# A change to a kernel

A Trainium2 kernel in raw Bass. Each change is traced through the code before it is run; then its result is given, and at the end why.

## The inputs

From the reference program:

~~~python
D_MODEL = 1024
BATCH = 1
SEQ = 256
DEPTH = 2
DEC_BATCH = 1
DEC_SEQ = 32
PAST_LEN = 512
CHUNK = 64
PLE_DIM = 256
MLA_HEADS = 8
NOPE_DIM = 64
ROPE_DIM = 32
V_DIM = 64
Q_LORA = 384
KV_LORA = 256
ROPE_THETA = 10000.0
Q_BLOCK = 128
ATTN_SCALE = (NOPE_DIM + ROPE_DIM) ** -0.5
HG_HEADS = 4
HG_DK = 128
HG_DV = 128
HG_FDIM = HG_HEADS * HG_DK
HG_IDIM = HG_HEADS * HG_DV
HG_BLOCK = 16
N_GROUPS = 4
EXPERTS_PER_GROUP = 8
N_EXPERTS = N_GROUPS * EXPERTS_PER_GROUP
TOP_K = 2
D_EXPERT = 512
MOE_BLOCK = 128
DN_ALPHA = (2 * DEPTH) ** 0.25
DN_BETA = (8 * DEPTH) ** -0.25
EPS = 1e-6
SPLITS = (Q_LORA, KV_LORA, ROPE_DIM, HG_FDIM, HG_FDIM, HG_IDIM, HG_IDIM, D_MODEL, D_MODEL)
D_IN = Q_LORA + KV_LORA + ROPE_DIM + 2 * HG_FDIM + 2 * HG_IDIM + 2 * D_MODEL
kernel_name = 'hybrid_mla_hgrn2_hmoe_stream_step'
~~~

The reference program's inputs, by name, type and shape:

~~~text
x_prompt: float32 [1, 256, 1024]
x_sample: float32 [1, 32, 1024]
p_prompt: float32 [2, 1, 256, 256]
p_sample: float32 [2, 1, 32, 256]
cache_ckv: float32 [2, 1, 512, 256]
cache_krope: float32 [2, 1, 512, 32]
state_hgrn: float32 [2, 1, 4, 128, 128]
ln0_g: float32 [1024]
ln0_b: float32 [1024]
w_in: float32 [2, 1024, 4768]
q_norm: float32 [2, 384]
w_uq: float32 [2, 384, 768]
kv_norm: float32 [2, 256]
w_uk: float32 [2, 256, 8, 64]
w_uv: float32 [2, 256, 8, 64]
hg_lb: float32 [2, 512]
hg_norm: float32 [2, 512]
w_br_a: float32 [2, 512, 1024]
w_br_b: float32 [2, 512, 1024]
w_out: float32 [2, 1024, 1024]
ln1_g: float32 [2, 1024]
ln1_b: float32 [2, 1024]
w_router_group: float32 [2, 1024, 4]
w_router_expert: float32 [2, 1024, 32]
w_e_gate: float32 [2, 32, 1024, 512]
w_e_up: float32 [2, 32, 1024, 512]
w_e_down: float32 [2, 32, 512, 1024]
w_ple: float32 [2, 256, 1024]
w_ple_gate: float32 [2, 1024, 1024]
ln2_g: float32 [2, 1024]
ln2_b: float32 [2, 1024]
~~~

## The kernel

This version passes the check below. Parts that the changes do not touch are left out, as marked.

~~~python
import numpy as np
import concourse.bass as bass
from concourse import mybir
from contextlib import ExitStack
F32 = mybir.dt.float32
I32 = mybir.dt.int32
U32 = mybir.dt.uint32
ALU = mybir.AluOpType
ACT = mybir.ActivationFunctionType
AX = mybir.AxisListType
D = 1024
SEQ, DEC, PAST = 256, 32, 512
DEPTH = 2
CHUNK = 64
HEADS, NOPE, ROPE, VDIM = 8, 64, 32, 64
QK = NOPE + ROPE
QL, KVL = 384, 256
# ... lines 18 to 21 left out
ALPHA = (2 * DEPTH) ** 0.25
# ... lines 23 to 25 left out
P = 128
NT = [128, 128, 32]
T0 = [0, 128, 256]
T = 288
# ... lines 30 to 35 stand in the diff
C_END = C_ROPE + 3 * 64
def constants():
# ... lines 38 to 56 left out
    for i in range(3):
        pos = (np.arange(P) + (T0[i] if i < 2 else PAST)).astype(np.float32)
# ... lines 59 to 62 left out
def mask_rows():
    r = np.zeros((2, 2, SEQ), np.float32)
    for i in range(2):
        r[0, i, 2 * i * CHUNK:(2 * i + 1) * CHUNK] = 1.0
# ... lines 67 to 78 stand in the diff
    out += [("pl",)]
    out += [("pg", j, h) for j in range(2) for h in range(2)]
    return out
PIECES = weight_pieces()
MOE_PIECES = [(w, h, e) for w in ("eg", "eu", "ed") for h in range(2) for e in range(QUAD)]
LAYER_PIECES = len(PIECES) + QUADS * len(MOE_PIECES)
OFF = dict(cq=(0, 384), kv=(384, 672), f=(672, 1184), q=(1184, 1696), i=(1696, 2208), g=(2208, 2720),
# ... lines 86 to 105 stand in the diff
        for h in range(HH):
            if h < HH - 1:
                j += [("E", t, h + 1, b) for b in range(SUM_BANKS[t])]
            j += [("A", t, h, b) for b in range(SUM_BANKS[t])]
# ... lines 110 to 120 stand in the diff
    j += [("pT", t) for t in range(3)]
# ... lines 122 to 140 left out
        for layer in range(DEPTH):
# ... lines 142 to 153 left out
    def number(self, key, g=0):
        return self.at[key][0] + 1 + (g * len(MOE_JOBS) if key[1] == "moe" else 0)
    def bank(self, key):
        return self.at[key][1]
    def uses(self, key, g=0):
        return self.at[key][2] + (g * self.moe_uses[self.at[key][1]] if key[1] == "moe" else 0)
class Steps:
    def __init__(self, eng, sem):
        self.eng, self.sem, self.n, self.per, self.g = eng, sem, 0, 0, None
    def step(self, ins):
        self.n += 1
        ins.then_inc(self.sem, 1)
        self.eng.wait_ge(self.sem, self.n if self.g is None else self.n + self.g * self.per)
    def enter(self, per):
        self.per, self.first = per, self.n
    def leave(self, turns):
        assert self.n - self.first == self.per, (self.n - self.first, self.per)
        self.n, self.g = self.first + turns * self.per, None
def last_use(key):
    name = key[0]
    if name in ("cq", "kv", "f", "q", "i", "g"):
# ... lines 175 to 177 left out
    if name in ("uk", "uv"):
        return ("aTs",)
# ... lines 180 to 185 stand in the diff
          ln0_g, ln0_b, w_in, q_norm, w_uq, kv_norm, w_uk, w_uv, hg_lb, hg_norm,
# ... lines 187 to 191 left out
    with ctx:
        def sb(name, cols, dt=F32):
            return ctx.enter_context(nc.sbuf_tensor(name, [P, cols], dt))
        def sem(name):
            return ctx.enter_context(nc.semaphore(name))
        ring = sb("ring", RING * SLOT)
        cst = sb("cst", C_END)
        x = sb("x_sb", 3 * D)[:, :].rearrange("p (t d) -> p t d", t=3)
        xT = sb("xT", 8 * T)[:, :].rearrange("p (c t) -> p c t", c=8)
        lnw = sb("lnw", 2 * D)[:, :].rearrange("p (k d) -> p k d", k=2)
# ... lines 202 to 208 left out
        def carve(start, *shape):
            n = int(np.prod(shape))
            assert start + n <= 22112
            a = arena[:, start:start + n]
            if len(shape) == 2:
                return a.rearrange("p (a b) -> p a b", a=shape[0])
            if len(shape) == 3:
                return a.rearrange("p (a b c) -> p a b c", a=shape[0], b=shape[1])
            return a
        cq = carve(0, 3, QL)
# ... lines 219 to 224 left out
        Y = 4320
# ... lines 226 to 228 left out
        ckvT = carve(Y + 3072, 2, T)
# ... lines 230 to 236 left out
        cT = carve(Y, 2, KEYS)
# ... lines 238 to 241 left out
        AT = Z + 1952
        aT = carve(AT, 4, T)
        H = AT + 1152
        lf = carve(H, 3, 512)
        hk = carve(H + 1536, 3, 512)
        hq = carve(H + 3072, 3, 512)
        hv = carve(H + 4608, 3, 512)
        hg = carve(H + 6144, 3, 512)
# ... lines 250 to 257 left out
        oT = carve(10240, 4, T)
# ... lines 259 to 266 stand in the diff
        pT = carve(3840, 2, T)
# ... lines 268 to 283 left out
        extra_w = [carve(13312 + i * SLOT, SLOT) for i in range(QUAD)]
        cst_c = cst[:, :]
# ... lines 286 to 291 stand in the diff
        suf = cst[:, C_SUF:C_SUF + P]
# ... lines 293 to 306 left out
        oss = sm[:, 96:108]
# ... lines 308 to 314 stand in the diff
        consts_in = sem("consts_in")
# ... lines 316 to 345 left out
        att_out = sem("att_out")
# ... lines 347 to 353 stand in the diff
        route_v = sem("route_v")
# ... lines 355 to 370 left out
        def job_done(eng, key, g=0):
            eng.wait_ge(matmuls_done, book.number(key, g))
        def job_read(eng, key, g=0):
            eng.wait_ge(bank_emptied[book.bank(key)], book.uses(key, g) + 1)
# ... lines 375 to 377 left out
        def emptied(ins, key):
            return ins.then_inc(bank_emptied[book.bank(key)], 1)
        def bank(key):
            return banks[book.bank(key)]
        def further_passes(eng, layer, turn, body, each_pass=None):
            eng.wait_ge(counts_out, layer + 1)
            fullest = eng.value_load(counts[0:1, 0:1], min_val=0, max_val=T)
            with eng.If(fullest > CAP):
                with eng.Fori(1, MAX_PASS) as k:
                    if each_pass:
                        each_pass()
                    with eng.Fori(0, QUADS) as g:
                        tokens = eng.value_load(counts[0:1, bass.ds(g + 1, 1)], min_val=0, max_val=T)
                        with eng.If(tokens > k * CAP):
                            body(g, eng.snap(turn))
                            eng.reg_add(turn, turn, 1)
# ... lines 394 to 399 left out
            return b[:, 0:4 * step].rearrange("p (c t) -> p c t", c=4)[:, :, 0:NT[t]]
# ... lines 401 to 407 stand in the diff
            shape[axis] = n
            return a.broadcast_to(shape)
        @block.sync
        def _(sp):
            def wait_used(n, g=0):
                layer, k = divmod(n, LAYER_PIECES)
                if k < len(PIECES):
                    job_done(sp, (layer,) + last_use(PIECES[k]))
                    return
                quad, i = divmod(k - len(PIECES), len(MOE_PIECES))
                w, h, _ = MOE_PIECES[i]
                if h == 0:
                    order = ("eg", "eu", "ed").index(w) + 1
                    sp.wait_ge(halves_used, 3 * (QUADS * layer + quad) + order + g * 3)
# ... lines 422 to 431 stand in the diff
            sp.dma_start(lnw[:, 0, :], ln0_g.partition_broadcast(P)).then_inc(ln0_in, 16)
            sp.dma_start(lnw[:, 1, :], ln0_b.partition_broadcast(P)).then_inc(ln0_in, 16)
            sp.dma_start(ident, consts[:, C_ID:C_ID + P]).then_inc(ident_in, 16)
            for layer in range(DEPTH):
                win = w_in[layer].rearrange("(p c) n -> p c n", c=8)
                for key in PIECES:
                    n = piece_number(layer, key)
                    name = key[0]
                    if n == RING // 2:
                        sp.dma_start(cst_c[:, C_ID + P:C_END], consts[:, C_ID + P:C_END]).then_inc(consts_in, 16)
                    if name in ("cq", "kv", "f", "q", "i", "g"):
                        a, b = OFF[name]
                        load(n, 4, b - a, win[:, 4 * key[1]:4 * key[1] + 4, a:b])
                    elif name in ("ga", "gb"):
# ... lines 446 to 467 left out
                with sp.Fori(0, QUADS - 1) as g:
                    for i, (w, h, e) in enumerate(MOE_PIECES):
                        src = experts[w][bass.ds(g * QUAD + (QUAD + e), 1), :, h, :].rearrange("e p n -> p e n")
                        load(first + len(MOE_PIECES) + i, 1, SLOT, src, g)
        @block.gpsimd
        def _(pool):
# ... lines 474 to 476 left out
            def load_ln(k, g_row, b_row):
                pool.wait_ge(ln_out, 3 * k)
                pool.dma_start(lnw[:, 0, :], g_row.partition_broadcast(P)).then_inc(lnw_in, 16)
                pool.dma_start(lnw[:, 1, :], b_row.partition_broadcast(P)).then_inc(lnw_in, 16)
            for layer in range(DEPTH):
# ... lines 482 to 495 left out
                for t in range(3):
                    job_read(pool, (layer, "kv", t))
                    dst = ckv_p[layer, 0, T0[t]:T0[t] + P, :] if t < 2 else ckv_s[layer, 0]
                    pool.dma_start(dst, ckv[0:NT[t], t, :]).then_inc(stored, 16)
                    pool.wait_ge(kr_out, 3 * layer + t + 1)
                    dst = krope_p[layer, 0, T0[t]:T0[t] + P, :] if t < 2 else krope_s[layer, 0]
                    pool.dma_start(dst, krp[0:NT[t], t, NOPE:QK]).then_inc(stored, 16)
# ... lines 503 to 506 left out
                job_read(pool, (layer, "aTs"))
                pool.memset(state[0][:, :, :], 0.0).then_inc(zeroed, 1)
                pool.dma_start(state[1][:, :, :], state_hgrn[layer, 0].rearrange("h k v -> k h v")).then_inc(state_in, 16)
                for i in range(2):
                    job_read(pool, (layer, "Sn", 1 + i))
                    dst = (state_p if i == 0 else state_s)[layer, 0].rearrange("h k v -> k h v")
                    pool.dma_start(dst, state[i][:, :, :]).then_inc(stored, 16)
                job_read(pool, (layer, "oT", 2))
# ... lines 515 to 521 stand in the diff
            pool.wait_ge(ln_out, 3 * (1 + 2 * DEPTH))
            for t in range(3):
                dst = y_prompt[0, T0[t]:T0[t] + P, :] if t < 2 else y_sample[0]
                pool.dma_start(dst, x[0:NT[t], t, :]).then_inc(stored, 16)
            pool.wait_ge(stored, 16 * (8 * DEPTH + 3))
        @block.tensor
        def _(pe):
            def open_bank(key, g=0):
                if book.at[key][2]:
# ... lines 531 to 538 stand in the diff
                return pe.matmul(out, lhsT, rhs, start=first, stop=last, skip_group_check=True)
            def project(layer, key, tiles, lhs, width, names, blocks=4):
                ns = [piece_number(layer, nm) for nm in names]
                for n in ns:
                    arrived(n)
                for t in tiles:
                    b = open_bank((layer,) + key + (t,))
                    k = 0
                    for n in ns:
                        w = slot(n)[:, 0:blocks * width].rearrange("p (c n) -> p c n", c=blocks)
                        for c in range(blocks):
                            first, last = k == 0, k == blocks * len(ns) - 1
                            tokens = lhs[:, k, T0[t]:T0[t] + NT[t]]
                            if t == 2 and width == 512:
                                for cols, out in cuts(b, t):
                                    ins = mm(out, tokens, w[:, c, cols], first, last)
                            else:
                                ins = mm(b[0:NT[t], 0:width], tokens, w[:, c, :], first, last)
                            k += 1
                    done(ins)
            def transposes(layer, key, parts, wait=None):
                b = open_bank((layer,) + key)
                for a, m, src in parts:
                    ins = pe.transpose(b[0:m, a:a + src.shape[0]], src, ident[0:src.shape[0], 0:src.shape[0]])
                done(ins)
            turn = pe.alloc_register("pe_turn")
            pe.reg_mov(turn, 0)
# ... lines 566 to 568 left out
            for layer in range(DEPTH):
# ... lines 570 to 573 left out
                for t in range(3):
                    for h in range(2):
# ... lines 576 to 582 stand in the diff
                    job_read(pe, (layer, "cq", t))
                    pe.wait_ge(kr_out, 3 * layer + t + 1)
                    n = NT[t]
                    transposes(layer, ("cT", t), [(c * P, P, cq[0:n, t, c:QL:3]) for c in range(3)]
                               + [(3 * P, QK, krp[0:n, t, :])])
# ... lines 588 to 594 stand in the diff
                    n = piece_number(layer, ("uq", h))
                    arrived(n)
                    w = slot(n)[:, 0:1152].rearrange("p (c n) -> p c n", c=3)
                    for t in range(3):
                        b = open_bank((layer, "uq", t, h))
                        for c in range(3):
                            ins = mm(b[0:NT[t], 0:384], cqT[:, c, T0[t]:T0[t] + NT[t]], w[:, c, :], c == 0, c == 2)
# ... lines 602 to 630 left out
                for i in range(2):
                    nkeys = P * (i + 1)
                    per = 512 // nkeys
                    for h in range(2):
                        job_read(pe, (layer, "qT", i, h))
                    for n in range(HEADS // per):
                        b = open_bank((layer, "S", i, n))
                        for k in range(per):
                            h = n * per + k
# ... lines 640 to 646 stand in the diff
                            transposes(layer, ("PT", i, kt, h),
# ... lines 648 to 662 left out
                for k in range(4):
                    transposes(layer, ("cc", k), [(c * P, P, cache[:, k, c:KVL:2]) for c in range(2)] + [(256, QK, krc[:, k, :])])
                combined("i", (2,))
# ... lines 666 to 671 stand in the diff
                b = open_bank((layer, "ql"))
# ... lines 673 to 676 left out
                for k in range(4):
                    job_read(pe, (layer, "cc", k))
                job_read(pe, (layer, "ql"))
                qs = qTs[0:QK, :, :].rearrange("p h q -> p (h q)")
                for r in range(2):
                    b = open_bank((layer, "ss", r))
                    for c in range(2):
                        mm(b[:, 0:PAST], qlatT[:, c, r * P:(r + 1) * P], cT[:, c, 0:PAST], c == 0, False)
                    done(mm(b[:, 0:PAST], qs[:, r * P:(r + 1) * P], kcT[0:QK, 0:PAST], False, True))
                b = open_bank((layer, "ss", 2))
                for r in range(2):
                    for c in range(2):
# ... lines 689 to 695 stand in the diff
                    parts = []
                    for kt in tiles:
# ... lines 698 to 704 stand in the diff
                for c in range(2):
# ... lines 706 to 709 left out
                combined("g", (2,))
                job_read(pe, (layer, "lat"))
                b = open_bank((layer, "aTs"))
# ... lines 713 to 728 left out
                def begin_tile(t):
# ... lines 730 to 732 left out
                    pe.wait_ge(lf_out, 3 * layer + t + 1)
# ... lines 734 to 741 stand in the diff
                    lo = FIRST_LEVEL[t]
# ... lines 743 to 771 left out
                    for h in range(HH):
                        c = slice(h * DK, (h + 1) * DK)
                        mm(b[0:n, c], att[0:n, h, 0:n], hv[0:n, t, c], True, False)
# ... lines 775 to 778 left out
                    for h in range(HH):
                        c = slice(h * DK, (h + 1) * DK)
                        ins = mm(b[:, c], hk[0:n, t, c], hv[0:n, t, c], True, True)
# ... lines 782 to 790 stand in the diff
                    job_read(pe, (layer, "oT", t))
# ... lines 792 to 798 stand in the diff
                    pe.wait_ge(mg_out, 6 * layer + 4 + t)
                    for h in range(2):
                        if t < 2:
                            parts = [((c % 4) * P, P, mg[:, t, c * P:(c + 1) * P]) for c in range(4 * h, 4 * h + 4)]
                        else:
                            parts = [(0, P, mg[:, t, h * P:(h + 1) * P])]
                        transposes(layer, ("mT", t, h), parts)
# ... lines 806 to 808 left out
                for t in range(3):
                    for h in range(2):
                        job_read(pe, (layer, "mT", t, h))
# ... lines 812 to 869 left out
                pe.wait_ge(sel_out, (QUADS + 1) * layer + 1)
# ... lines 871 to 875 left out
                with pe.Fori(0, QUADS) as g:
# ... lines 877 to 892 left out
                    pe.wait_ge(sel_out, (QUADS + 1) * layer + 2 + g)
# ... lines 894 to 965 left out
        def _(act):
# ... lines 967 to 976 left out
            def read_x(key_name, layer, dst):
                for t in range(3):
# ... lines 979 to 981 left out
                    src = transposed(bank(key), t, key_name == "mT")
                    emptied(act.copy(dst[:, 0:4, T0[t]:T0[t] + n], src), key)
            turn = act.alloc_register("act_turn")
# ... lines 985 to 987 left out
            for layer in range(DEPTH):
# ... lines 989 to 1008 left out
                if layer == 1:
                    act.wait_ge(lb_v, 1)
                    step(act.activation(one_mlb, ln_lb, ACT.Sigmoid, scale=-1.0))
# ... lines 1012 to 1014 left out
                    for t in range(3):
                        act.wait_ge(f_gap, t + 1)
                        w = fw[0:NT[t], t, :]
# ... lines 1018 to 1036 stand in the diff
                        job_done(act, key)
                        emptied(act.copy(q[0:NT[t], t, 384 * h:384 * h + 384], bank(key)[0:NT[t], 0:384]), key)
                for t in range(2):
                    key = (layer, "V", t)
                    job_done(act, key)
                    emptied(act.copy(val[:, t, :], bank(key)[:, :]), key)
                for t in range(2):
                    key = (layer, "qT", t, 0)
                    job_done(act, key)
                    src = bank(key)[0:QK, :].rearrange("p (h t) -> p h t", h=4)
                    emptied(act.copy(qT[0:QK, 0:4, T0[t]:T0[t] + P], src), key)
                key = (layer, "qTs")
                job_done(act, key)
                emptied(act.copy(qTs[0:QK, :, :], bank(key)[0:QK, 0:256].rearrange("p (h t) -> p h t", h=HEADS)), key)
                for i in range(2):
                    nkeys = P * (i + 1)
                    per = 512 // nkeys
                    for n in range(HEADS // per):
                        key = (layer, "S", i, n)
                        act.wait_ge(nmax, 8 * layer + 2 * i + n + 1)
                        for k in range(per):
                            h = n * per + k
# ... lines 1059 to 1065 stand in the diff
                        emptied(act.copy(probT[:, kt, 0:4, :], bank(key)[:, :].rearrange("p (h t) -> p h t", h=4)), key)
                    key = (layer, "aT", i)
                    job_done(act, key)
                    emptied(act.copy(aT[:, :, T0[i]:T0[i] + P], bank(key)[:, :].rearrange("p (c t) -> p c t", c=4)), key)
                for k in range(4):
                    key = (layer, "cc", k)
                    job_done(act, key)
                    b = bank(key)
# ... lines 1074 to 1079 stand in the diff
                new = bank((layer, "ss", 2))
                for r in range(2):
                    key = (layer, "ss", r)
# ... lines 1083 to 1086 left out
                                         bias=nb[:, r:r + 1], scale=SCALE, accum_out=psum_[:, 2 * r + 1:2 * r + 2])
                    if r == 0:
# ... lines 1089 to 1095 stand in the diff
                    if i == 0:
                        ins = act.copy(probT_s[:, 0:2, :], bank(key)[:, :].rearrange("p (k t) -> p k t", k=2))
# ... lines 1098 to 1108 stand in the diff
                def decays(t, h):
# ... lines 1110 to 1118 left out
                def begin_tile(t):
# ... lines 1120 to 1122 left out
                    emptied(act.copy(hqT[:, :, 0:n], bank(key)[:, :].rearrange("p (h t) -> p h t", h=HH)[:, :, 0:n]), key)
                    decays(t, 0)
                begin_tile(0)
                for t in range(3):
                    n = NT[t]
                    key = (layer, "suf", t)
                    job_done(act, key)
# ... lines 1130 to 1135 stand in the diff
                        c = slice(h * DK, (h + 1) * DK)
# ... lines 1137 to 1139 left out
                    o4 = oss[0:n, 4 * t:4 * t + 4]
# ... lines 1141 to 1164 stand in the diff
                    job_done(act, key)
                    src = bank(key)[:, 0:256].rearrange("p (c t) -> p c t", c=2)[:, :, 0:NT[t]]
                    emptied(act.copy(pT[:, :, T0[t]:T0[t] + NT[t]], src), key)
                layer_norm(1 + 2 * layer, (0, 1))
                for j in range(2):
                    for t in range(3):
                        w = held(t)
                        key = (layer, "pl", j, t)
                        job_done(act, key)
                        emptied(act.copy(pgate[:, t, w * j:w * j + w], bank(key)[:, 0:w]), key)
                    if j == 0:
                        layer_norm(1 + 2 * layer, (2,))
                read_x("t1", layer, xT)
# ... lines 1178 to 1210 left out
                def more(g, n):
                    for r in range(6):
                        act.wait_ge(more_matmuls, n * 9 + 1 + (0, 2, 3, 4, 5, 7)[r])
                        for e in range(QUAD):
                            src = experts[r // 2][bass.ds(g * QUAD + e, 1), :, r % 2, :].rearrange("e p n -> p (e n)")
                            act.dma_start(extra_w[e], src).then_inc(more_weights, 16)
                        if r == 2:
                            act.activation(eh[:, :], banks[3][:, :], ACT.Silu).then_inc(more_gated, 1)
# ... lines 1219 to 1227 left out
        def _(dve):
            steps = Steps(dve, vec_step)
            step = steps.step
            def layer_norm(k, t, src):
# ... lines 1232 to 1241 left out
                dve.tensor_tensor(xt, xt, lnw[0:n, 1, :], ALU.add).then_inc(ln_out, 1)
            def read_x(key_name, layer, dst):
                for t in range(3):
# ... lines 1245 to 1247 left out
                    src = transposed(bank(key), t, key_name == "mT")
# ... lines 1249 to 1257 left out
            turn = dve.alloc_register("dve_turn")
# ... lines 1259 to 1264 left out
            for layer in range(DEPTH):
# ... lines 1266 to 1290 left out
                for t in range(3):
# ... lines 1292 to 1302 left out
                    else:
                        dve.tensor_tensor(kt, kt, one_mlb[0:n, :], ALU.mult).then_inc(hk_out, 1)
# ... lines 1305 to 1340 left out
                for i in range(2):
                    nkeys = P * (i + 1)
                    per = 512 // nkeys
                    for n in range(HEADS // per):
# ... lines 1345 to 1348 left out
                        dve.tensor_scalar(nb[:, hs], mx[:, hs], -SCALE, None, ALU.mult).then_inc(nmax, 1)
                    for n in range(HEADS // per):
# ... lines 1351 to 1354 left out
                        dve.tensor_tensor(pr, pr, bcast(prec[:, hs], 2, nkeys), ALU.mult).then_inc(prob_out, 1)
# ... lines 1356 to 1365 left out
                for r in range(2):
# ... lines 1367 to 1370 left out
                    dve.tensor_scalar(nb[:, r:r + 1], mx[:, 2 * r:2 * r + 1], -SCALE, None, ALU.mult).then_inc(nmax, 1)
                for r in range(2):
# ... lines 1373 to 1380 left out
                    dve.tensor_scalar(pr, pr, prec[:, r:r + 1], None, ALU.mult).then_inc(prob_s_out, 1)
# ... lines 1382 to 1384 left out
                def products(t, h):
# ... lines 1386 to 1395 left out
                    dve.tensor_tensor(qo, d[:, 0:nl, :], bcast(hqT[:, h, 0:n], 1, nl), ALU.mult).then_inc(qh_out, 1)
                    dve.tensor_tensor(ko, d[:, 0:nl, :], bcast(hkT[:, h, 0:n], 1, nl), ALU.mult).then_inc(kh_out, 1)
# ... lines 1398 to 1406 left out
                for t in range(3):
# ... lines 1408 to 1412 left out
                    dve.tensor_tensor(hk[0:n, t, :], hk[0:n, t, :], osb[0:n, :], ALU.mult).then_inc(ksuf_out, 1)
                    for h in range(HH):
# ... lines 1415 to 1418 left out
                        for k in range(nbk):
# ... lines 1420 to 1424 left out
                            src = bank(key)[0:n, 0:nn * n].rearrange("p (l t) -> p l t", l=nn)
                            emptied(dve.tensor_tensor(a[0:n, ls, :], src, m, ALU.mult), key)
# ... lines 1427 to 1433 left out
                    for h in range(HH):
                        c = slice(h * DK, (h + 1) * DK)
                        ins = dve.scalar_tensor_tensor(osb[0:n, c], bank(key)[0:n, c], oss[0:n, 4 * t + h:4 * t + h + 1],
# ... lines 1437 to 1443 stand in the diff
                    if t == 0:
# ... lines 1445 to 1448 left out
                    for h in range(HH):
                        c = slice(h * DK, (h + 1) * DK)
                        ins = dve.scalar_tensor_tensor(st[:, h, :], st[:, h, :], bend[:, 4 * t + h:4 * t + h + 1],
                                                       bank(key)[:, c], ALU.mult, ALU.add)
                    emptied(ins, key)
                    job_read(dve, key)
# ... lines 1455 to 1476 stand in the diff
                        dve.tensor_tensor(part, part, other, ALU.add).then_inc(mg_out, 1)
                read_x("mT", layer, mT)
                for j in range(2):
                    for t in range(3):
                        key = (layer, "wo", j, t)
                        job_done(dve, key)
                        for cols, src in cuts(bank(key), t):
                            xt = x[0:NT[t], t, 512 * j + cols.start:512 * j + cols.stop]
                            ins = dve.scalar_tensor_tensor(xt, xt, ALPHA, src, ALU.mult, ALU.add)
# ... lines 1486 to 1490 left out
                for t in range(3):
# ... lines 1492 to 1513 left out
                    dve.tensor_scalar(r[:, 42:43], r[:, 24:25], -1.0, None, ALU.mult).then_inc(route_e, 1)
# ... lines 1515 to 1596 left out
                def more(g, n):
# ... lines 1598 to 1605 left out
                    dve.tensor_tensor(hid[:, :], eh[:, :], banks[4][:, :], ALU.mult).then_inc(more_read, 1)
# ... lines 1607 to 1645 left out
~~~

## The check

Each version is built for the chip and then run in the instruction-level simulator with its race detector on. The run must end, and the outputs must be finite and agree with the reference within bounds. A version can fail by a data race, a semaphore race, a deadlock, NaN or inf, wrong values, a read of memory that it has not written, or a refusal by the build. The simulator fills memory that was never written with NaN and refuses most reads of bytes that still belong to an earlier tile.

## Change 1, to the kernel above

~~~diff
--- before.py
+++ after.py
@@ -30,6 +30,7 @@
 KEYS = PAST + DEC
 LEVELS = 7
 RING, SLOT = 8, 2048
+EXTRA = 4
 QUAD, QUADS, CAP = 4, EXPERTS // 4, 32
 MAX_PASS = -(-T // CAP)
 C_ID, C_LEV, C_SUF, C_MASK, C_TRI, C_ONE, C_IOTA, C_ROPE = np.cumsum([0, 128, 1024, 128, 1024, 128, 128, 32]).tolist()
@@ -67,12 +68,13 @@
         r[1, i, (2 * i + 1) * CHUNK:(2 * i + 2) * CHUNK] = -BIG
     return r
 SUM_BANKS = [2, 2, 1]
+EARLY_GATES = [[("ga", 0, 1)], [("gb", 0, 0)], [("gb", 0, 2), ("gb", 0, 1)]]
 FIRST_LEVEL = [0, 0, 2]
 def weight_pieces():
     out = []
-    out += [(name, h) for name in ("cq", "kv", "f", "q") for h in range(2)]
+    out += [(name, h) for name in ("cq", "kv", "f", "q", "i") for h in range(2)]
     out += [("uq", 0), ("uq", 1), ("uk", 0), ("uv", 0)]
-    out += [(name, h) for name in ("i", "g") for h in range(2)]
+    out += [("g", 0), ("g", 1)]
     for j in range(2):
         out += [("ga", j, 0), ("ga", j, 1), ("gb", j, 0), ("gb", j, 1), ("bra", j), ("brb", j)]
     out += [("wo", j, h) for j in range(2) for h in range(2)]
@@ -86,20 +88,19 @@
            ga=(2720, 3744), gb=(3744, 4768))
 def tensor_jobs():
     j = [("tx", t, h) for t in range(3) for h in range(2)]
-    for name in ("cq", "kv", "f"):
+    for name in ("cq", "kv", "f", "q"):
         j += [(name, t) for t in range(3)]
-    j += [("cT", t) for t in range(3)] + [("kvT", t) for t in range(3)]
-    j += [("q", t) for t in range(3)]
+    j += [("cT", t) for t in range(3)] + [("kvT", t) for t in range(3)] + [("i", 0)]
     j += [("uq", t, h) for h in range(2) for t in range(3)]
     j += [("kT", i) for i in range(4)] + [("V", t) for t in range(2)]
     j += [("qT", t, h) for t in range(2) for h in range(2)] + [("qTs",)]
     for i in range(2):
-        j += [("S", i, n) for n in range(2 + 2 * i)] + [("i", i)]
+        j += [("S", i, n) for n in range(2 + 2 * i)] + [("i", 1) if i == 0 else ("g", 0)]
         j += [("PT", i, kt, h) for kt in range(i + 1) for h in range(2)]
         j += [("aT", i)]
-    j += [("cc", k) for k in range(4)] + [("i", 2)] + [("wuT", i) for i in range(4)] + [("ql",)]
-    j += [("ss", 0), ("ss", 1), ("ss", 2), ("g", 0)] + [("PTs", i) for i in range(3)]
-    j += [("g", 1), ("lat",), ("g", 2), ("aTs",)]
+    j += [("cc", k) for k in range(4)] + [("i", 2)] + [("wuT", i) for i in range(4)] + [("g", 1), ("ql",)]
+    j += [("ss", 0), ("ss", 1), ("ss", 2), ("ga", 0, 0)] + [("PTs", i) for i in range(3)]
+    j += [("ga", 0, 2), ("lat",), ("g", 2), ("aTs",)]
     j += [("hq", 0), ("hk", 0), ("E", 0, 0, 0), ("E", 0, 0, 1)]
     for t in range(3):
         j += [("suf", t)]
@@ -110,11 +111,7 @@
         j += [("o", t), ("Sn", t)]
         if t < 2:
             j += [("hq", t + 1), ("hk", t + 1)] + [("E", t + 1, 0, b) for b in range(SUM_BANKS[t + 1])]
-        j += [("ga", 0, t)]
-        if t == 2:
-            j += [("gb", 0, 0)]
-        j += [("oT", t)]
-    j += [("gb", 0, 1), ("gb", 0, 2)]
+        j += EARLY_GATES[t] + [("oT", t)]
     j += [(w, 0, t) for w in ("bra", "brb") for t in range(3)]
     j += [(w, 1, t) for w in ("ga", "gb", "bra", "brb") for t in range(3)]
     j += [("mT", t, h) for t in range(3) for h in range(2)]
@@ -180,6 +177,22 @@
     if name == "pl":
         return ("pl", 1, 2)
     return (name, key[1], 2)
+def place_pieces():
+    slots, fills, before = [], [], []
+    count, last = [0] * (RING + EXTRA), [None] * (RING + EXTRA)
+    for layer in range(DEPTH):
+        start = len(PIECES) * layer
+        order = [(start + k) % RING for k in range(len(PIECES))]
+        turn = list(range(RING, RING + EXTRA)) + [(start + len(PIECES) + k) % RING for k in range(RING)]
+        order += turn * (QUADS * len(MOE_PIECES) // len(turn))
+        for i in order:
+            slots.append(i)
+            fills.append(count[i])
+            before.append(last[i])
+            count[i] += 1
+            last[i] = len(slots) - 1
+    return slots, fills, before
+SLOT_OF, FILLS, BEFORE = place_pieces()
 def piece_number(layer, key):
     return layer * LAYER_PIECES + PIECES.index(key)
 def build(nc, x_prompt, x_sample, p_prompt, p_sample, cache_ckv, cache_krope, state_hgrn,
@@ -259,8 +272,11 @@
         state = [carve(11392, HH, DK), carve(11904, HH, DK)]
         att = carve(12416, HH, 128)
         mg = carve(H, 3, D)
-        gate_a = [lnw.rearrange("p k d -> p (k d)")[:, 0:1536].rearrange("p (t n) -> p t n", t=3), carve(H + 3072, 3, 512)]
-        gate_b = carve(H + 4608, 3, 512)
+        early = lnw.rearrange("p k d -> p (k d)")
+        gate_a = [[early[:, 0:512], early[:, 512:1024], early[:, 1024:1536]]]
+        gate_a += [[carve(H + 3072 + 512 * t, 512) for t in range(3)]]
+        gate_b = [[early[:, 1536:2048], None, early[:, 1536 - P:1536]]]
+        gate_b += [[carve(H + 4608 + 512 * t, 512) for t in range(3)]]
         mT = xT
         acc = carve(0, 3, D)
         pin = carve(3072, 3, PLE)
@@ -286,6 +302,7 @@
         counts = sb("counts", 16, I32)
         rtmp = sb('rtmp', HEADS * 64)[:, :].rearrange('p (h c) -> p h c', h=HEADS)
         lbtmp = rtmp[:, :, :].rearrange('p h c -> p (h c)')
+        gate_b[0][1] = lbtmp
         ident = cst[:, C_ID:C_ID + P]
         levs = cst[:, C_LEV:C_LEV + 1024].rearrange("p (l t) -> p l t", l=8)
         maskc = cst[:, C_MASK:C_MASK + 1024].rearrange("p (l t) -> p l t", l=8)
@@ -308,7 +325,7 @@
         mvs = sm[:, 108:114]
         bend = sm[:, 116:128]
         banks = [ctx.enter_context(nc.psum_tensor(f"bank{b}", [P, 512], F32)) for b in range(BANKS)]
-        ring_full = [sem(f"ring_full{i}") for i in range(RING)]
+        ring_full = [sem(f"ring_full{i}") for i in range(RING + EXTRA)]
         halves_used = sem("halves_used")
         matmuls_done = sem("matmuls_done")
         bank_emptied = [sem(f"bank_emptied{b}") for b in range(BANKS)]
@@ -347,7 +364,8 @@
         ksuf_out = sem("ksuf_out")
         o_sq = sem("o_sq")
         o_out = sem("o_out")
-        first_gate = sem("first_gate")
+        early_gates = sem("early_gates")
+        out_gates = sem("out_gates")
         mg_out = sem("mg_out")
         x_mix = sem("x_mix")
         route_e = sem("route_e")
@@ -401,7 +419,8 @@
         def held(t):
             return 512 if t < 2 else P
         def slot(n):
-            return ring[:, (n % RING) * SLOT:(n % RING + 1) * SLOT]
+            i = SLOT_OF[n]
+            return ring[:, i * SLOT:(i + 1) * SLOT] if i < RING else extra_w[i - RING]
         def bcast(ap, axis, n):
             a = ap.unsqueeze(axis)
             shape = list(a.shape)
@@ -422,10 +441,12 @@
                 else:
                     job_done(sp, (layer, "moe") + dict(eg=("G",), eu=("U",), ed=("Y", 1))[w], g + quad)
             def load(n, c, cols, src, g=0):
-                if n >= RING:
-                    wait_used(n - RING, g)
+                if SLOT_OF[n] >= RING and n % LAYER_PIECES < len(PIECES) + EXTRA:
+                    job_done(sp, (n // LAYER_PIECES, "mT", 2, 1))
+                elif BEFORE[n] is not None:
+                    wait_used(BEFORE[n], g)
                 dst = slot(n)[:, 0:c * cols].rearrange("p (c n) -> p c n", c=c)
-                sp.dma_start(dst, src).then_inc(ring_full[n % RING], 16)
+                sp.dma_start(dst, src).then_inc(ring_full[SLOT_OF[n]], 16)
             for t in range(3):
                 src = x_prompt[0, T0[t]:T0[t] + P, :] if t < 2 else x_sample[0]
                 sp.dma_start(x[0:NT[t], t, :], src).then_inc(x_in, 16)
@@ -515,7 +536,7 @@
                 for t in range(3):
                     src = p_prompt[layer, 0, T0[t]:T0[t] + P, :] if t < 2 else p_sample[layer, 0]
                     pool.dma_start(pin[0:NT[t], t, :], src).then_inc(ple_in, 16)
-                job_read(pool, (layer, "bra", 0, 2))
+                job_read(pool, (layer, "brb", 0, 2))
                 load_ln(1 + 2 * layer, ln1_g[layer], ln1_b[layer])
                 load_ln(2 + 2 * layer, ln2_g[layer], ln2_b[layer])
                 pool.wait_ge(stored, 16 * 8 * (layer + 1))
@@ -531,8 +552,8 @@
                     pe.wait_ge(bank_emptied[book.bank(key)], book.uses(key, g))
                 return bank(key)
             def arrived(n, g=0):
-                per = len(MOE_PIECES) // RING
-                pe.wait_ge(ring_full[n % RING], 16 * (n // RING + 1) + g * (16 * per))
+                per = len(MOE_PIECES) // (RING + EXTRA)
+                pe.wait_ge(ring_full[SLOT_OF[n]], 16 * (FILLS[n] + 1) + g * (16 * per))
             def done(ins, n=1):
                 return ins.then_inc(matmuls_done, n)
             def mm(out, lhsT, rhs, first, last):
@@ -576,7 +597,9 @@
                         job_read(pe, (layer, "tx", t, h))
                 def combined(name, tiles=range(3)):
                     project(layer, (name,), tiles, xT, OFF[name][1] - OFF[name][0], [(name, 0), (name, 1)])
-                for name in ("cq", "kv", "f"):
+                def gate(name, j, tiles):
+                    project(layer, (name, j), tiles, xT, 512, [(name, j, 0), (name, j, 1)])
+                for name in ("cq", "kv", "f", "q"):
                     combined(name)
                 pe.wait_ge(consts_in, 16)
                 for t in range(3):
@@ -588,7 +611,7 @@
                 for t in range(3):
                     job_read(pe, (layer, "kv", t))
                     transposes(layer, ("kvT", t), [(c * P, P, ckv[0:NT[t], t, c:KVL:2]) for c in range(2)])
-                combined("q")
+                combined("i", (0,))
                 for t in range(3):
                     job_read(pe, (layer, "cT", t))
                 for h in range(2):
@@ -640,7 +663,7 @@
                             ins = mm(b[:, k * nkeys:(k + 1) * nkeys], qT[0:QK + 2, h, T0[i]:T0[i] + P],
                                      kT[0:QK + 2, h, 0:nkeys], True, True)
                         done(ins)
-                    combined("i", (i,))
+                    combined(*(("i", (1,)) if i == 0 else ("g", (0,))))
                     pe.wait_ge(prob_out, 6 * layer + (2 if i == 0 else 6))
                     for kt in range(i + 1):
                         for h in range(2):
@@ -666,6 +689,7 @@
                 for i in range(4):
                     transposes(layer, ("wuT", i), [((2 * (h % 2) + c) * P, NOPE, wk[:, c, h * NOPE:(h + 1) * NOPE])
                                                    for h in (2 * i, 2 * i + 1) for c in range(2)])
+                combined("g", (1,))
                 for i in range(4):
                     job_read(pe, (layer, "wuT", i))
                 job_read(pe, (layer, "qTs"))
@@ -689,7 +713,7 @@
                         mm(b[:, r * DEC:(r + 1) * DEC], qlatT[:, c, r * P:(r + 1) * P], ckvT[:, c, T0[2]:T], c == 0, False)
                     ins = mm(b[:, r * DEC:(r + 1) * DEC], qs[:, r * P:(r + 1) * P], kcT[0:QK, PAST:KEYS], False, True)
                 done(ins)
-                combined("g", (0,))
+                gate("ga", 0, (0,))
                 pe.wait_ge(prob_s_out, 2 * (layer + 1))
                 for i in range(3):
                     tiles = (2 * i, 2 * i + 1) if i < 2 else (4,)
@@ -698,7 +722,7 @@
                         n = min(P, KEYS - kt * P)
                         parts += [((kt % 2) * 256 + r * P, n, prob_s[:, r, kt * P:kt * P + n]) for r in range(2)]
                     transposes(layer, ("PTs", i), parts)
-                combined("g", (1,))
+                gate("ga", 0, (2,))
                 for i in range(3):
                     job_read(pe, (layer, "PTs", i))
                 b = open_bank((layer, "lat"))
@@ -734,8 +758,6 @@
                     transposes(layer, ("hq", t), [(h * P, DK, hq[0:n, t, h * DK:(h + 1) * DK]) for h in range(HH)])
                     transposes(layer, ("hk", t), [(h * P, DK, hk[0:n, t, h * DK:(h + 1) * DK]) for h in range(HH)])
                     sums(t, 0)
-                def gate(name, j, tiles):
-                    project(layer, (name, j), tiles, xT, 512, [(name, j, 0), (name, j, 1)])
                 begin_tile(0)
                 for t in range(3):
                     n = NT[t]
@@ -782,9 +804,8 @@
                     done(ins)
                     if t < 2:
                         begin_tile(t + 1)
-                    gate("ga", 0, (t,))
-                    if t == 2:
-                        gate("gb", 0, (0,))
+                    for name, j, k in EARLY_GATES[t]:
+                        gate(name, j, (k,))
                     pe.wait_ge(o_out, 3 * layer + t + 1)
                     transposes(layer, ("oT", t), [(h * P, P, osb[0:n, h * DK:(h + 1) * DK]) for h in range(HH)])
                 for t in range(3):
@@ -792,7 +813,7 @@
                 for j in range(2):
                     if j == 1:
                         gate("ga", 1, range(3))
-                    gate("gb", j, range(3) if j else (1, 2))
+                        gate("gb", 1, range(3))
                     project(layer, ("bra", j), range(3), aT, 512, [("bra", j)])
                     project(layer, ("brb", j), range(3), oT, 512, [("brb", j)])
                 for t in range(3):
@@ -1018,19 +1039,24 @@
                         step(act.activation(w, w, ACT.Abs))
                         step(act.activation(w, w, ACT.Exp, scale=-1.0))
                         act.activation(w, w, ACT.Ln, bias=1.0).then_inc(f_add, 1)
-                for t in range(3):
-                    key = (layer, "kvT", t)
-                    job_done(act, key)
-                    src = bank(key)[:, 0:256].rearrange("p (c t) -> p c t", c=2)[:, :, 0:NT[t]]
-                    emptied(act.copy(ckvT[:, :, T0[t]:T0[t] + NT[t]], src), key)
                 def projected(name, dst, t, func):
                     key = (layer, name, t)
                     job_done(act, key)
                     for cols, z in cuts(bank(key), t):
                         ins = act.activation(dst[0:NT[t], t, cols], z, func)
                     emptied(ins, key)
+                def early_gate(name, t):
+                    key, w = (layer, name, 0, t), held(t)
+                    job_done(act, key)
+                    emptied(act.copy(dict(ga=gate_a, gb=gate_b)[name][0][t][:, 0:w], bank(key)[:, 0:w]), key)
                 for t in range(3):
                     projected("q", hq, t, ACT.Silu)
+                for t in range(3):
+                    key = (layer, "kvT", t)
+                    job_done(act, key)
+                    src = bank(key)[:, 0:256].rearrange("p (c t) -> p c t", c=2)[:, :, 0:NT[t]]
+                    emptied(act.copy(ckvT[:, :, T0[t]:T0[t] + NT[t]], src), key)
+                projected("i", hv, 0, ACT.Copy)
                 for h in range(2):
                     for t in range(3):
                         key = (layer, "uq", t, h)
@@ -1059,7 +1085,7 @@
                             ins = act.activation(prob[:, h, 0:nkeys], bank(key)[:, k * nkeys:(k + 1) * nkeys], ACT.Exp,
                                                  bias=nb[:, h:h + 1], scale=SCALE, accum_out=psum_[:, h:h + 1])
                         emptied(ins, key)
-                    projected("i", hv, i, ACT.Copy)
+                    projected(*(("i", hv, 1) if i == 0 else ("g", hg, 0)), ACT.Copy)
                     for kt in range(i + 1):
                         key = (layer, "PT", i, kt, 0)
                         job_done(act, key)
@@ -1074,6 +1100,7 @@
                     act.copy(cT[:, :, k * P:(k + 1) * P], b[:, 0:256].rearrange("p (c t) -> p c t", c=2))
                     emptied(act.copy(kcT[0:QK, k * P:(k + 1) * P], b[0:QK, 256:384]), key)
                 projected("i", hv, 2, ACT.Copy)
+                projected("g", hg, 1, ACT.Copy)
                 key = (layer, "ql")
                 job_done(act, key)
                 emptied(act.copy(qlatT[:, :, :], bank(key)[:, :].rearrange("p (c t) -> p c t", c=2)), key)
@@ -1089,7 +1116,7 @@
                         ins.then_inc(smax_s, 1)
                     else:
                         emptied(ins, (layer, "ss", 2))
-                projected("g", hg, 0, ACT.Silu)
+                early_gate("ga", 0)
                 for i in (0, 2):
                     key = (layer, "PTs", i)
                     job_done(act, key)
@@ -1098,11 +1125,11 @@
                     else:
                         ins = act.copy(probT_s[0:DEC, 4, :], bank(key)[0:DEC, 0:256])
                     emptied(ins, key)
-                projected("g", hg, 1, ACT.Silu)
+                early_gate("ga", 2)
                 key = (layer, "lat")
                 job_done(act, key)
                 emptied(act.copy(latT[:, :, :], bank(key)[:, :].rearrange("p (c t) -> p c t", c=2)), key)
-                projected("g", hg, 2, ACT.Silu)
+                projected("g", hg, 2, ACT.Copy)
                 key = (layer, "aTs")
                 job_done(act, key)
                 emptied(act.copy(aT[:, :, T0[2]:T], bank(key)[:, 0:128].rearrange("p (c t) -> p c t", c=4)), key)
@@ -1130,6 +1157,11 @@
                     emptied(act.activation(osb[0:n, :], bank(key)[0:n, :], ACT.Exp), key)
                     for h in range(1, HH):
                         decays(t, h)
+                    if t == 0:
+                        for k in range(3):
+                            z = hg[0:NT[k], k, :]
+                            job_read(act, (layer, "g", k))
+                            act.activation(z, z, ACT.Silu).then_inc(out_gates, 1)
                     key = (layer, "o", t)
                     job_done(act, key)
                     for h in range(HH):
@@ -1141,24 +1173,22 @@
                     rstd(o4, o4, 1.0 / DK, n, o_sq)
                     if t < 2:
                         begin_tile(t + 1)
-                    key = (layer, "ga", 0, t)
-                    job_done(act, key)
-                    emptied(act.copy(gate_a[0][:, t, 0:held(t)], bank(key)[:, 0:held(t)]), key)
+                    for name, _, k in EARLY_GATES[t]:
+                        early_gate(name, k)
                     key = (layer, "oT", t)
                     job_done(act, key)
                     emptied(act.copy(oT[:, :, T0[t]:T0[t] + n], bank(key)[:, :].rearrange("p (h t) -> p h t", h=HH)[:, :, 0:n]), key)
-                for t in range(3):
-                    z = gate_a[0][:, t, 0:held(t)]
-                    job_read(act, (layer, "ga", 0, t))
-                    act.activation(z, z, ACT.Sigmoid).then_inc(first_gate, 1)
-                for j, name, dst in ((0, "gb", gate_b), (1, "ga", gate_a[1]), (1, "gb", gate_b)):
+                for name, dst in (("ga", gate_a), ("gb", gate_b)):
+                    for t in range(3):
+                        z = dst[0][t][:, 0:held(t)]
+                        job_read(act, (layer, name, 0, t))
+                        act.activation(z, z, ACT.Sigmoid).then_inc(early_gates, 1)
+                for name, dst in (("ga", gate_a), ("gb", gate_b)):
                     for t in range(3):
                         w = held(t)
-                        key = (layer, name, j, t)
-                        if j == 1 and name == "gb":
-                            act.wait_ge(mg_out, 6 * layer + t + 1)
+                        key = (layer, name, 1, t)
                         job_done(act, key)
-                        emptied(act.activation(dst[:, t, 0:w], bank(key)[:, 0:w], ACT.Sigmoid), key)
+                        emptied(act.activation(dst[1][t][:, 0:w], bank(key)[:, 0:w], ACT.Sigmoid), key)
                 read_x("mT", layer, mT)
                 for t in range(3):
                     key = (layer, "pT", t)
@@ -1437,7 +1467,7 @@
                                                        hn_row[0:n, c], ALU.mult, ALU.mult)
                     emptied(ins, key)
                     job_read(dve, key)
-                    job_read(dve, (layer, "g", t))
+                    dve.wait_ge(out_gates, 3 * layer + t + 1)
                     dve.tensor_tensor(osb[0:n, :], osb[0:n, :], hg[0:n, t, :], ALU.mult).then_inc(o_out, 1)
                     key = (layer, "Sn", t)
                     job_done(dve, key)
@@ -1455,22 +1485,24 @@
                     if t < 2:
                         job_read(dve, (layer, "hq", t + 1))
                         products(t + 1, 0)
+                def gate_ready(name, j, t):
+                    if j == 0:
+                        dve.wait_ge(early_gates, 6 * layer + ("ga", "gb").index(name) * 3 + t + 1)
+                    else:
+                        job_read(dve, (layer, name, j, t))
                 for j in range(2):
                     for t in range(3):
                         w = held(t)
                         part = mg[:, t, w * j:w * j + w]
                         key = (layer, "bra", j, t)
-                        if j == 0:
-                            dve.wait_ge(first_gate, 3 * layer + t + 1)
-                        else:
-                            job_read(dve, (layer, "ga", j, t))
+                        gate_ready("ga", j, t)
                         job_done(dve, key)
-                        emptied(dve.tensor_tensor(part, gate_a[j][:, t, 0:w], bank(key)[:, 0:w], ALU.mult), key)
+                        emptied(dve.tensor_tensor(part, gate_a[j][t][:, 0:w], bank(key)[:, 0:w], ALU.mult), key)
                     for t in range(3):
                         w = held(t)
-                        part, other = mg[:, t, w * j:w * j + w], gate_b[:, t, 0:w]
+                        part, other = mg[:, t, w * j:w * j + w], gate_b[j][t][:, 0:w]
                         key = (layer, "brb", j, t)
-                        job_read(dve, (layer, "gb", j, t))
+                        gate_ready("gb", j, t)
                         job_done(dve, key)
                         emptied(dve.tensor_tensor(other, other, bank(key)[:, 0:w], ALU.mult), key)
                         job_read(dve, key)
~~~

### Trace

1. The hunks in order.
- `EXTRA = 4`: four more weight slots.
- `EARLY_GATES`, `weight_pieces`: the "i" pieces move ahead of "uq"; job-0 gates get the order ga1 | gb0 | gb2, gb1.
- `tensor_jobs`: q, i, g and ga move earlier; job numbers and banks change.
- `place_pieces`: `SLOT_OF`, `FILLS`, `BEFORE` replace `n % RING`.
- `gate_a`, `gate_b`: the j=0 gates go into `lnw` and `lbtmp`; the j=1 gates stay at H+3072 and H+4608.
- `ring_full` grows to 12 semaphores; `first_gate` becomes `early_gates` and `out_gates`.
- `slot`, `load`, `arrived`: use the new tables; slots 8 to 11 are `extra_w`.
- Pool: `load_ln` waits on brb(0,2), formerly bra(0,2).
- PE: i, g, ga and gb are issued in the new places.
- ACT: same reorder; `early_gate`; Silu of `hg` and Sigmoid of the gates done in place later.
- DVE: waits `out_gates` and `gate_ready`.

2. Do the slot tables stay consistent? `PIECES` has 10 + 4 + 2 + 12 + 4 + 1 + 4 = 37 entries. `MOE_PIECES` has 24, `QUADS` is 8, so a layer has 37 + 192 = 229. Layer 0 dense pieces take slots k % 8, the last being 36 % 8 = 4. Then `turn` = 8, 9, 10, 11, 5, 6, 7, 0, 1, 2, 3, 4, of length 12, repeated 192 / 12 = 16 times. Layer 1 starts at 37 % 8 = 5, which is next in rotation. Each quad fills every slot 24 / 12 = 2 times, and `per = len(MOE_PIECES) // (RING + EXTRA)` = 2 matches the 16 * 2 per turn in `arrived`. Closed.

3. Do loop-carried `BEFORE` values hold? In the `Fori` over g, n is `first + 24 + i`. For i = 0 the previous owner is 12 back, quad 0 piece 12; for i = 12 it is quad 1 piece 0; for i = 23 it is quad 1 piece 11. `wait_used` adds g to each, so the target advances with the turn. Quad 0 pieces 0 to 3 use slots 8 to 11 and wait on `mT(2,1)`. Closed by `elif BEFORE[n] is not None: wait_used(BEFORE[n], g)`.

4. May the extra slots (columns 13312 to 21503 of the arena) be filled after `mT(2,1)`? They can cover `mg`, the j=1 gates and `hg`. PE transposes of `mg` follow `mg_out`, which follows the DVE reads of the gates and `hg`. The Trainium skill's TensorE page states that matmuls complete in program order, so `mT(2,1)` done covers those. The placement of buffers in lines 268 to 283 is left out, so nothing is concluded about them. For the overflow passes, ACT's write waits on `more_matmuls`; the PE half of that is also left out.

5. Is each dense weight slot kept until its last reader? `load` waits with `job_done(sp, (layer,) + last_use(PIECES[k]))`. `last_use` ends in `return (name, key[1], 2)`, unchanged. For ("ga", 0, h) that yields ("ga", 0, 2). Could an omitted branch catch ga? The first printed test lists cq, kv, f, q, i, g; uk and uv return `("aTs",)`; pl is separate. Three lines, 175 to 177, are out: the return of the first test, then an `if` and return. "uq" must have that one, since its keys are (uq, t, h) and the default would name a key that does not exist, (uq, 0, 2). So ga and gb take the default.

6. The new job order for ga, j=0: `("ga", 0, 0)` before PTs, `("ga", 0, 2)` after PTs, and `EARLY_GATES[0] = [("ga", 0, 1)]` after `o` and `Sn` of tile 0. The last reader of the ga pieces is therefore ("ga", 0, 1), numbered well after ("ga", 0, 2). In the passing order the ga jobs ran in tile order 0, 1, 2, so tile 2 was truly last.

7. Who refills that slot, and when? Indices: cq 0-1, kv 2-3, f 4-5, q 6-7, i 8-9, uq 10-11, uk 12, uv 13, g 14-15, ga0 16-17, gb0 18-19, bra0 20, brb0 21, ga1 22-23, gb1 24-25, bra1 26. Piece 24, ("gb", 1, 0), takes slot 24 % 8 = 0, owned by piece 16, ("ga", 0, 0). Piece 25 takes slot 1, owned by 17.

8. What holds the sync queue before piece 24? Piece 20 waits for `aTs` (slot of uk, 12), 21 likewise, 22 and 23 wait for ("g", 2), which precedes `aTs`. Piece 24 waits for ("ga", 0, 2), which also precedes `aTs`. So once `aTs` completes, sync may issue pieces 20 to 25 with no further wait. PE at that point still has to run hq, hk, the E sums, suf, the A jobs, o(0), Sn(0), begin_tile(1), and only then `gate("ga", 0, (1,))`, which reads slots 0 and 1.

9. Does any other wait order that read before the DMA? `arrived(16)` only needs `ring_full[0]` ≥ 16 * (2 + 1) = 48 for the third fill of slot 0; the fourth fill raises it to 64 and the test still passes. It is a lower bound and does not protect the slot. The load is unordered with the PE read, and it is likely to land first, since PE waits on many DVE and ACT steps in between. ga(0,1) would then be multiplied by columns of gb, j=1.

10. gb, j=0: `EARLY_GATES[2]` runs gb(0,2) then gb(0,1), while `last_use` names ("gb", 0, 2). Pieces 26 and 27 reuse slots 2 and 3 of pieces 18 and 19 after gb(0,2), so gb(0,1) is exposed the same way, by one job.

11. Pool and `lnw`: `gate_b[0][2] = early[:, 1536 - P:1536]` is columns 1408 to 1535, inside `lnw[:, 1, :]`. DVE multiplies `other` by the brb bank and signals `emptied`, then waits on itself and reads `other` again in `dve.tensor_tensor(part, part, other, ALU.add)`. Pool waits only on `job_read(pool, (layer, "brb", 0, 2))`; its `ln_out` target 3 * (1 + 2 * layer) was met before this layer's first cq job. The DMA into `lnw[:, 1, :]` may therefore meet that last add. A second unordered pair.

12. Remaining places. gate_a[0][2] uses 1024 to 1151, clear of 1408. gate_b[0][0] uses 1536 to 2047. `early_gates` gives 6 per layer, ga 1-3 and gb 4-6, matching `6 * layer + index * 3 + t + 1`. `out_gates` gives 3 per layer, produced by ACT before it waits for `o(0)`, so DVE's wait is satisfiable. ACT's order q, kvT, i0, uq and g1, ql, ga0, PTs, ga2, lat, g2 follows PE's order apart from kvT after q, where q is also the earlier job. No cycle appears. Bank choice by the book is left out.

13. Ranking. The slot reuse in steps 5 to 9 is met first, in layer 0, and holds on every schedule as a missing order between a DMA write into ring slots 0 and 1 and the matmul reads of ga(0,1). Steps 10 and 11 are later faults of the same kind. Wrong values would follow, but the race detector should report the unordered accesses first. Forecast: failure by a data race.

Verdict before the run: it fails with a data race (chance of passing: 3 in 100).

### Result

The version failed with a data race.

~~~text
RaceCondition: Single-core race (core 0)
READ(ring) without proper synchronization with prior op WRITE(ring) that updates ring_full0 to 64, but this READ only waited on ring_full0 >= 48. The prior op is SDMA packets on HWDGE queue of SP (qSPDynamicHW) engines 0,1,2,3,4,5,6,7,8,9,10,11,12,13,14,15 (#31 on engine 0).
Prior Instruction I-100 :  SP DMACopy wait:S[matmuls_done]>=77 out=[dt.float32@ring_set:[[16384, 128], [512, 4], [1, 512]]] in=[dt.float32@in_w_in_set+4256:[[38144, 128], [4768, 4], [1, 512]]] queue=qSPDynamicHW mode=Copy oob_is_err=True cce_op=AluOpType.bypass single_packet=False ant_dge_precooked=True  update:S[ring_full0]+=16
Current Instruction I-1494 :  PE Matmult wait:S[bank_emptied1]>=13 out=[dt.float32@bank1_set:[[512, 128], [1, 512]]] in=[dt.float32@ring_set:[[16384, 128], [1, 512]], dt.float32@xT_set+128:[[2304, 128], [1, 128]]] start_tensor_calc=True stop_tensor_calc=False tile_size=(128, 128) tile_position=(0, 0) 
~~~

## Trying a fix

Steps 5 to 9 found it: the WRITE raising `ring_full0` to 64 is piece 24, released by `matmuls_done` >= 77, which is ga(0,2); the unprotected READ of `ring`, waiting only on 48, is ga(0,1). The patch also mends steps 10 and 11.

~~~diff
--- before.py
+++ after.py
@@ -177,4 +177,6 @@
     if name == "pl":
         return ("pl", 1, 2)
+    if name in ("ga", "gb") and key[1] == 0:
+        return (name, 0, 1)
     return (name, key[1], 2)
 def place_pieces():
@@ -537,5 +539,5 @@
                     src = p_prompt[layer, 0, T0[t]:T0[t] + P, :] if t < 2 else p_sample[layer, 0]
                     pool.dma_start(pin[0:NT[t], t, :], src).then_inc(ple_in, 16)
-                job_read(pool, (layer, "brb", 0, 2))
+                pool.wait_ge(mg_out, 6 * layer + 3)
                 load_ln(1 + 2 * layer, ln1_g[layer], ln1_b[layer])
                 load_ln(2 + 2 * layer, ln2_g[layer], ln2_b[layer])
~~~

Pieces 24 to 27 now wait for the true last readers, ga(0,1) and gb(0,1), which need only pieces 16 to 19, so no cycle arises. The third `mg_out` of the layer follows every j=0 add, so Pool cannot overwrite `lnw` under them; the DVE reaches it without the new norm rows. The remaining risk is a hidden overlap of early `extra_w` fills or `lbtmp` with buffers in left-out lines. Chance of passing: 80 in 100.

The patched version passed the check.

The run confirms that both waits together leave no reported race and no deadlock, with values within bounds; the patched version was not run on a chip. The patch cures the fault: pieces 24 to 27 and the `lnw` reload are released later, after reads that must come first, and the new job order, slots and buffers of the change all stay. The gb half and the Pool hunk were not tested alone, so they rest on the code.

## Why change 1 failed

The rule comes from the code: a slot may be refilled only after its last reader in job order, and where no other wait orders the refill, `last_use` has to name that job or a later one. In the passing kernel the ga and gb jobs of j = 0 ran in tile order, so the fixed tile 2 in `return (name, key[1], 2)` was truly last.

A chip could be harmed too: by the Trainium skill's architecture page, engines meet only through semaphores, and here none stops the DMA from replacing weights before the matmul reads them.

The trace in hindsight. Steps 5 to 9 decided it, and the message confirms them. Step 12 wrongly lists kvT after q as an exception, since PE too runs q before kvT; the verdict does not rest on it. Step 5 inferred the default branch from left-out lines; the wait value in the message settles that inference for ga. Step 9's guess that the load lands first fits the message, which lists the write as the prior op. Steps 10 and 11 were not run as separate failures. The patched version has neither fault: `last_use` now names tile 1 for gb, and Pool waits for `mg_out` at 6 * layer + 3, after the last add of j = 0.

To carry over. When jobs that share a weight slot are reordered, check that the key which frees the slot for the next load still names the last of those jobs or a later one, or that another wait orders the load after it. When a buffer moves into memory that a DMA later reloads, check that the DMA waits for its last read.
